# A change to a kernel

A Trainium2 kernel in Tile for eight cores. Each change is traced through the code before it is run; then its result is given, and at the end why.

## The inputs

From the reference program:

~~~python
D_MODEL = 1024
BATCH = 1
SEQ = 256
DEPTH = 1
GRID_W = 64
CTX_LEN = 256
HGRN_HEADS = 4
HGRN_DK = 128
HGRN_DV = 128
HGRN_W = HGRN_HEADS * HGRN_DK
GLA_HEADS = 4
GLA_DK = 64
GLA_DV = 128
GLA_WK = GLA_HEADS * GLA_DK
GLA_WV = GLA_HEADS * GLA_DV
GLA_GATE_RANK = 16
GLA_GATE_NORMALIZER = 16.0
CHUNK = 64
IN_SIZES = (HGRN_W, HGRN_W, HGRN_W, HGRN_W, HGRN_W,
            GLA_WK, GLA_WK, GLA_WV, GLA_GATE_RANK, GLA_GATE_RANK, GLA_WV,
            D_MODEL, D_MODEL)
IN_DIM = sum(IN_SIZES)
N_EXPERTS = 32
TOP_K = 4
D_EXPERT = 1024
SWIGLU_LIMIT = 7.0
SWIGLU_ALPHA = 1.702
MOE_BLOCK = 256
NORM_EPS = 1e-6
kernel_name = "hybrid_hgrn2_gla_moe_prefix_dit"
_drawn_inputs = setup_float32
def setup_float32(seed: int = 0) -> dict:
    key = jax.random.key(0)
    ks = jax.random.split(key, 27)
    nrm = lambda k, shape, s: jax.random.normal(k, shape, jnp.float32) * s
    gain = lambda k, shape: 1.0 + 0.02 * jax.random.normal(k, shape, jnp.float32)
    D, E, F = D_MODEL, N_EXPERTS, D_EXPERT
    return {
        "x": nrm(ks[0], (BATCH, SEQ, D), 1.0),
        "c": nrm(ks[1], (BATCH, D), 1.0),
        "ctx": nrm(ks[2], (BATCH, CTX_LEN, D), 1.0),
        "c_ctx": nrm(ks[3], (D,), 1.0),
        "w_ada": nrm(ks[4], (DEPTH, D, 6 * D), 0.5 * D ** -0.5),
        "b_ada": nrm(ks[5], (DEPTH, 6 * D), 0.01),
        "g_pre_mix": gain(ks[6], (DEPTH, D)),
        "g_post_mix": gain(ks[7], (DEPTH, D)),
        "g_pre_ffn": gain(ks[8], (DEPTH, D)),
        "g_post_ffn": gain(ks[9], (DEPTH, D)),
        "w_in": nrm(ks[10], (DEPTH, D, IN_DIM), D ** -0.5),
        "hgrn_lb": nrm(ks[11], (DEPTH + 1, 2, HGRN_W), 0.1),
        "hgrn_norm_w": gain(ks[12], (DEPTH, HGRN_DV)),
        "gla_gk_w2": nrm(ks[13], (DEPTH, 2, GLA_GATE_RANK, GLA_WK), GLA_GATE_RANK ** -0.5),
        "gla_gk_b": nrm(ks[14], (DEPTH, 2, GLA_WK), 0.1),
        "gla_norm_w": gain(ks[15], (DEPTH, GLA_DV)),
        "w_up_a": nrm(ks[16], (DEPTH, HGRN_W, D), HGRN_W ** -0.5),
        "w_up_b": nrm(ks[17], (DEPTH, GLA_WV, D), GLA_WV ** -0.5),
        "w_o": nrm(ks[18], (DEPTH, D, D), D ** -0.5),
        "w_router": nrm(ks[19], (DEPTH, D, E), D ** -0.5),
        "b_router": nrm(ks[20], (DEPTH, E), 0.01),
        "w_gate": nrm(ks[21], (DEPTH, E, D, F), D ** -0.5),
        "b_gate": nrm(ks[22], (DEPTH, E, F), 0.01),
        "w_up": nrm(ks[23], (DEPTH, E, D, F), D ** -0.5),
        "b_up": nrm(ks[24], (DEPTH, E, F), 0.01),
        "w_down": nrm(ks[25], (DEPTH, E, F, D), F ** -0.5),
        "b_down": nrm(ks[26], (DEPTH, E, D), 0.01),
    }
def setup_float32(seed=0):
    import zlib
    import numpy as np
    out = dict(_drawn_inputs(seed))
    spreads = {}
    factors = {'g_post_mix': 4.354,
     'g_post_ffn': 8.0,
     'hgrn_norm_w': 7.767,
     'gla_norm_w': 4.674,
     'b_router': 2.9,
     'b_gate': 8.0,
     'b_up': 8.0,
     'b_down': 8.0}
    for name, (base, spread) in spreads.items():
        noise = np.random.default_rng([zlib.crc32(name.encode()), seed]).standard_normal(out[name].shape)
        drawn = base * np.exp(spread * noise) if base else spread * noise
        out[name] = __import__('jax').numpy.asarray(drawn.astype(out[name].dtype))
    for name, factor in factors.items():
        out[name] = (out[name] * factor).astype(out[name].dtype)
    return out
def setup_inputs():
    return {k: jnp.asarray(v).astype(jnp.bfloat16) for k, v in setup_float32(0).items()}
~~~

## The kernel

This version passes the check below. Parts that the changes do not touch are left out, as marked.

~~~python
import numpy as np
import concourse.bass as bass
import concourse.tile as tile
from concourse import mybir
F32 = mybir.dt.float32
F16 = mybir.dt.float16
BF = mybir.dt.bfloat16
U16 = mybir.dt.uint16
I32 = mybir.dt.int32
AF = mybir.ActivationFunctionType
OP = mybir.AluOpType
AX = mybir.AxisListType
P = 128
EPS = 1e-6
CAP = 128
GROUPS = [list(range(8))]
def input_shard_spec():
    k = ("core_a", "core_b", "hbm")
    e = (None, k, None, None)
    b = (None, k, None)
    return {
        "w_gate": e, "w_up": e, "w_down": e, "b_gate": b, "b_up": b, "b_down": b,
        "w_up_a": (None, None, k), "w_up_b": (None, None, k), "w_o": b,
    }
def _consts():
    p = np.arange(P)[:, None]
    q = np.arange(P)[None, :]
    f32 = [np.eye(P)]
    f32.append(((p // 64 == q // 64) & (p % 16 == q % 16)) * 1.0)
    f32 += [np.where(p < 64, 1.0, -1.0), np.where(p < 64, -1.0, 1.0), np.where(p < 64, 0.0, -1.0), np.where(p < 64, 1.0, 0.0)]
    f16 = [np.eye(P), (p < q) * 1.0, np.broadcast_to(q - 1000.0, (P, P))]
    for ql in range(2):
        f16.append((np.arange(32)[None, :] == ql * 16 + p % 16) * 1.0)
    f16.append(np.concatenate([np.repeat(np.eye(4), P, axis=1), np.zeros((28, 4 * P)), np.ones((1, 4 * P)), np.zeros((P - 33, 4 * P))]))
    same = p // 64 == q // 64
    msk = [same & (p <= q)] * 4 + [same & (p >= q)] * 4
    cat = lambda l, d: np.ascontiguousarray(np.concatenate(l, axis=1).astype(d))
    return cat(f32, np.float32), cat(f16, np.float16), cat([m * 1 for m in msk], np.uint16)
class Arena:
    def __init__(self, pool, base, end):
        self.pool, self.at, self.end = pool, base, end
    def __call__(self, name, shape, dt, at=None):
        n = int(np.prod(shape[1:])) * SZ[dt]
        n = (n + 31) // 32 * 32
        if at is None:
            at = self.at
            self.at += n
        assert at + n <= self.end, (name, at, n, self.end)
        return self.pool.tile(shape, dt, name=name, tag=name, offset=at)
SZ = {F32: 4, F16: 2, BF: 2, U16: 2, I32: 4}
def kernel(tc, ins, outs):
    nc = tc.nc
    V, A, T, G, S = nc.vector, nc.scalar, nc.tensor, nc.gpsimd, nc.sync
# ... lines 54 to 56 left out
    SYNC = mybir.DependencyInfo(mybir.DependencyClass.Sync, mybir.DependencyReason.DATA)
    with tc.sbuf_pool(name="sb", bufs=1) as sb, tc.psum_pool(name="ps", bufs=1) as pp, tc.manual_schedule():
        SLOT = 16384
        NS = 10
        XB = NS * SLOT + 11 * 1024 + 512
        hi = Arena(sb, NS * SLOT, XB)
        xa = Arena(sb, XB, 212800)
        lo = Arena(sb, 5 * SLOT, 8 * SLOT)
        lo2 = Arena(sb, 8 * SLOT, NS * SLOT)
        pcount = [0]
        def ps(shape, dt, bank, name=None):
            pcount[0] += 1
            nm = name or f"ps{pcount[0]}"
            return pp.tile(shape, dt, name=nm, tag=nm, offset=bank * 2048)
        def after(ins_, dep):
            tc.add_manual_dep(ins_.ins, dep.ins.name, SYNC, reason="order")
        cc, blocks = [None], []
        def open_(outs_, n):
            blocks.append(tc.collective(replica_groups=GROUPS, shared_outs=[o[:] for o in outs_], sems=n))
            cc[0] = blocks[-1].__enter__()
        def close():
            blocks.pop().__exit__(None, None, None)
        ctb = hi("ctb", [P, 260], F32)
        idf, blk = ctb[:, 0:128], ctb[:, 128:256]
        s_, ns_, nb_, fm_ = (ctb[:, 256 + k : 257 + k] for k in range(4))
        cth = hi("cth", [P, 960], F16)
        idh, tri, iot = cth[:, 0:128], cth[:, 128:256], cth[:, 256:384]
        selR = [cth[:, 384 + 32 * k : 416 + 32 * k] for k in range(2)]
        sel4 = cth[0:4, 448:960].rearrange("p (e n) -> p e n", e=4)
        ones = hi("ones", [P, P], F32)
        oneh = hi("oneh", [P, P], F16)
        idb = hi("idb", [P, P], BF)
        epst = hi("epst", [P, 1], F32)
        vc = lo("vc", [16, P], BF)
        v1 = lo("v1", [56, P], BF)
        v2 = lo("v2", [P, P], BF)
        xt = lo("xt", [P, 4, 1024], BF)
        wada1 = lo("wada1", [P, 8, 256], BF)
        SCR = lo.at
        scr = lo("scr", [P, 1024], BF)
        scr2 = lo("scr2", [P, 1024], BF)
        dg = lo("dg", [P, 2, 4, P], F16)
        ma1 = hi("ma1", [P, 8, 4], F32)
        open_([ma1], 1)
        A.preload_act_table_set("natural_log_exp_and_others")
        pids = S.partition_id()
        pidg = G.partition_id()
        A.dma_start(out=vc[0:8, :], in_=ins["c"][0].rearrange("(k p) -> k p", p=P))
        A.dma_start(out=vc[8:16, :], in_=ins["c_ctx"].rearrange("(k p) -> k p", p=P))
        A.dma_start(out=ctb[:], in_=ctab[:, :])
        wav = ins["w_ada"][0].rearrange("(k p) f -> p k f", p=P)
        S.dma_start(out=wada1[:], in_=wav[:, :, bass.ds(pids * 256, 256)])
        A.dma_start(out=xt[:, 0:2, :], in_=ins["ctx"][0].rearrange("(t p) d -> p t d", p=P))
        S.dma_start(out=v1[8:56, :], in_=ins["b_ada"][0].rearrange("(k p) -> k p", p=P))
        S.dma_start(out=v1[0:8, :], in_=ins["g_pre_mix"][0].rearrange("(k p) -> k p", p=P))
        A.dma_start(out=xt[:, 2:4, :], in_=ins["x"][0].rearrange("(t p) d -> p t d", p=P))
        V.memset(epst[:], EPS)
        V.memset(v2[:], 0.0)
        wiv = ins["w_in"][0].rearrange("(k p) f -> p k f", p=P)
        def pair(dst, lo_, width, reg, n):
            return [S.dma_start(out=dst(d), in_=wiv[:, :, bass.ds(reg + (lo_ + d * width), n)]) for d in range(2)]
        wz = lo("wz", [P, 8, 2, 64], BF)
        w2 = lo("w2", [64, P], BF)
        wg = lo("wg", [P, 8, 2, P], BF)
        wq = lo("wq", [P, 8, P], BF)
        wv = lo("wv", [P, 8, 2, 128], BF)
        wog = lo("wog", [P, 8, P], BF)
        wmg = lo("wmg", [P, 8, 2, 128], BF)
        wada2 = lo("wada2", [P, 8, 512], BF)
        G.memset(w2[:], 0.0)
        G.memset(wg[:], 0.0)
        V.memset(ones[:], 1.0)
        V.memset(oneh[:], 1.0)
        G.dma_start(out=w2[32:48, 0:32], in_=ins["gla_gk_w2"][0, 0][:, bass.ds(pidg * 32, 32)])
        G.dma_start(out=w2[48:64, 64:96], in_=ins["gla_gk_w2"][0, 1][:, bass.ds(pidg * 32, 32)])
        G.dma_start(out=v2[32:34, :].rearrange("l (d c) -> l d c", d=2), in_=ins["hgrn_lb"][:, :, bass.ds(pidg * 64, 64)])
        G.dma_start(
            out=v2[34:35, :].rearrange("l (d c) -> l d c", d=2)[:, :, 0:32],
            in_=ins["gla_gk_b"][0:1, :, bass.ds(pidg * 32, 32)],
        )
        HF = lo2.at
        hf = lo2("hf", [P, 8, 256], F32)
        hT = lo2("hT", [P, 8, 512], F16)
        hL = lo2("hL", [P, 8, 256], F16)
        V.tensor_copy(idb[:], idf)
        pc_ = ps([P, 16], BF, 0)
        T.transpose(pc_[:], vc[:], idb[0:16, 0:16])
        ce = hi("ce", [P, 16], F32)
        cf = hi("cf", [P, 16], F32)
        cT = hi("cT", [P, 2, 2, 8], F16)
        A.activation(ce[:], pc_[:], AF.Exp, scale=-1.0)
        V.tensor_scalar(ce[:], ce[:], 1.0, None, OP.add)
        V.reciprocal(ce[:], ce[:])
        V.tensor_tensor(cf[:], pc_[:], ce[:], OP.mult)
# ... lines 151 to 157 left out
        V.tensor_copy(md1[:], pm1[:, :, 0])
        V.tensor_tensor(md1[:], md1[:], pm1[:, :, 1], OP.add)
        def send(i, dst, src, **kw):
            return cc[0].remote_dma_broadcast_einops(kw.pop("view", dst), src, remote_sem=cc[0].sems[i], **kw)
        def recv(i, dst, inc):
            cc[0].wait_inc(cc[0].sems[i], inc, acquire=[dst])
# ... lines 164 to 169 left out
        v1b = lo("v1b", [26, P], BF)
        mk = xa("mk", [P, 2, 4, P], U16)
        late = [S.dma_start(out=wg[:, :, 1, 32:64], in_=wiv[:, :, 3584:3616])]
        late += pair(lambda d: wg[:, :, d, 0:32], 2560, 256, pids * 32, 32)
# ... lines 174 to 179 left out
        G.dma_start(out=cth[:], in_=ctab16[:, :])
        G.dma_start(out=mk[:], in_=ctabm[:, :].rearrange("p (d c i) -> p d c i", d=2, c=4))
        for r, nm in ((0, "g_post_mix"), (8, "g_pre_ffn"), (16, "g_post_ffn")):
            G.dma_start(out=v1b[r : r + 8, :], in_=ins[nm][0].rearrange("(k p) -> k p", p=P))
        G.dma_start(out=v1b[24:25, :], in_=ins["hgrn_norm_w"][:, :])
        G.dma_start(out=v1b[25:26, :], in_=ins["gla_norm_w"][:, :])
        slots = []
        loads = []
        def load(e, m, at, paced=True):
            w = sb.tile([P, 8, 1024], BF, name=f"ew{len(slots)}", tag=f"ew{len(slots)}", offset=at)
            src = ins[("w_gate", "w_up", "w_down")[m]][0, e].rearrange("(k p) f -> p k f", p=P)
            for q in range(8):
                d = S.dma_start(out=w[:, q : q + 1, :], in_=src[:, q : q + 1, :])
                if paced:
                    after(d, loads[-4] if len(loads) >= 4 else late[8 + len(loads)])
                    loads.append(d)
            slots.append(w)
            return w
        xw = Arena(sb, 212800 - 7168, 212800)
        wup = xw("wup", [P, 8, 128], BF)
        wo = xw("wo", [P, 1024], BF)
        S.dma_start(out=wup[:, 0:4, :], in_=ins["w_up_a"][0].rearrange("(k p) f -> p k f", p=P))
        S.dma_start(out=wup[:, 4:8, :], in_=ins["w_up_b"][0].rearrange("(k p) f -> p k f", p=P))
        S.dma_start(out=wo[:], in_=ins["w_o"][0])
        xs = xw("xs", [P, 256], BF)
        for b in range(2):
            for q in range(4):
                S.dma_start(out=xs[b * 64 + q * 16 : b * 64 + q * 16 + 16, :], in_=ins["x"][0, bass.ds(pids * 16 + 128 * b, 16), q * 256 : q * 256 + 256])
        wrt = xw("wrt", [P, 8, 32], BF)
        S.dma_start(out=wrt[:], in_=ins["w_router"][0].rearrange("(k p) e -> p k e", p=P))
        brt = xw("brt", [32, 32], BF)
        S.dma_start(out=brt[:], in_=ins["b_router"][0:1, :].broadcast_to([32, 32]))
        ws = [load(i // 3, i % 3, i * SLOT) for i in range(5)]
        wrf = xw("wrf", [P, 8, 32], F32)
        ssq = hi("ssq", [P, 4], F32)
        rst = hi("rst", [P, 4], F32)
        for t in range(4):
            if t % 2 == 0:
                A.activation(scr[:], xt[:, t, :], AF.Square, accum_out=ssq[:, t : t + 1])
            else:
                V.scalar_tensor_tensor(scr2[:], xt[:, t, :], 1.0, xt[:, t, :], OP.mult, OP.mult, accum_out=ssq[:, t : t + 1])
        A.activation(rst[:], ssq[:], AF.Ln, scale=1.0 / 1024, bias=epst[:])
        A.activation(rst[:], rst[:], AF.Exp, scale=-0.5)
        rh = hi("rh", [P, 4], F16)
        rl = hi("rl", [P, 4], F32)
        V.tensor_copy(rh[:], rst[:])
        V.tensor_tensor(rl[:], rst[:], rh[:], OP.subtract)
        for t in (2, 3, 0, 1):
            A.activation(dg[:, 0, t, :], idf, AF.Copy, scale=rst[:, t : t + 1])
            V.tensor_scalar(dg[:, 1, t, :], idf, rl[:, t : t + 1], None, OP.mult)
        pv1 = ps([P, 56], BF, 2)
        T.transpose(pv1[:], v1[:], idb[0:56, 0:56])
        vec1 = hi("vec1", [P, 56], F32)
# ... lines 233 to 240 left out
        mav = ma1[:].rearrange("p r (j w) -> p w (r j)", j=2)
        V.tensor_tensor(ab[:, 1], mav[:, :, 0:8], bada[:, 0:8].unsqueeze(1).broadcast_to([P, 2, 8]), OP.add)
        V.tensor_tensor(t1[:], mav[:, :, 8:16], bada[:, 8:16].unsqueeze(1).broadcast_to([P, 2, 8]), OP.add)
        V.scalar_tensor_tensor(ab[:, 0], t1[:], 1.0, vec1[:, 0:8].unsqueeze(1).broadcast_to([P, 2, 8]), OP.add, OP.mult)
        G.tensor_copy(wg[:, :, :, 64:96], wg[:, :, :, 0:32])
        G.tensor_copy(wq[:, :, 64:128], wq[:, :, 0:64])
        for k in range(8):
            pt = ps([P, 512], F32, (k + 4) % 8)
            for t in (2, 3, 0, 1):
                for l_ in range(2):
                    T.matmul(pt[:, t * 128 : (t + 1) * 128], lhsT=xt[:, t, k * 128 : (k + 1) * 128], rhs=dg[:, l_, t, :], start=l_ == 0, stop=l_ == 1)
            A.activation(hf[:, k, :], pt[:, 256:512], AF.Identity, scale=ab[:, 0, 0, k : k + 1], bias=ab[:, 1, 0, k : k + 1])
            V.tensor_scalar(hT[:, k, 0:256], pt[:, 0:256], ab[:, 0, 1, k : k + 1], ab[:, 1, 1, k : k + 1], OP.mult, OP.add)
            (G if k % 2 else V).tensor_copy(hT[:, k, 256:512], hf[:, k, :])
        for k in range(0, 8, 2):
            G.tensor_tensor(hL[:, k : k + 2, :], hf[:, k : k + 2, :], hT[:, k : k + 2, 256:512], OP.subtract)
# ... lines 257 to 262 left out
        V.tensor_tensor(lb[:, 0:1], vec2[:, 1:2], vec2[:, 0:1], OP.subtract)
        A.activation(lb[:, 0:1], lb[:, 0:1], AF.Exp)
        V.tensor_scalar(lb[:, 0:1], lb[:, 0:1], 1.0, None, OP.add)
        V.reciprocal(lb[:, 1:2], lb[:, 0:1])
        V.tensor_scalar(lb[:, 2:3], lb[:, 1:2], -1.0, 1.0, OP.mult, OP.add)
        V.tensor_scalar(lb[:, 3:4], lb[:, 1:2], 1.0, None, OP.subtract)
        lb0, oml, nom = lb[:, 1:2], lb[:, 2:3], lb[:, 3:4]
        gkb = vec2[:, 2:3]
        ngkb = hi("ngkb", [P, 1], F32)
        V.tensor_scalar(ngkb[:], gkb, -1.0, None, OP.mult)
        gk16 = hi("gk16", [P, 1], F32)
        V.tensor_scalar(gk16[:], gkb, 1.0 / 16, None, OP.mult)
        def proj(psl, w, movs):
            n = 8 * len(movs)
            for i in range(n):
                T.matmul(psl, lhsT=w(i % 8), rhs=movs[i // 8](i % 8), start=i == 0, stop=i == n - 1)
        allt = lambda k: hT[:, k, :]
        xtok = lambda k: hT[:, k, 256:512]
        xlow = lambda k: hL[:, k, :]
        vsb = xa("vsb", [P, 4, 256], F16)
        def proj_v(half):
            pv = ps([P, 2, 256], F32, 5 + half)
            for t2 in range(2):
                t = half * 2 + t2
                n = 16 if half else 8
                for i in range(n):
                    st = hL[:, i % 8, t2 * 128 : (t2 + 1) * 128] if i >= 8 else hT[:, i, t * 128 : (t + 1) * 128]
                    T.matmul(pv[:, t2, :], lhsT=st, rhs=wv[:, i % 8].rearrange("p d c -> p (d c)"), start=i == 0, stop=i == n - 1)
            return pv
# ... lines 292 to 294 left out
        proj(pz[:], lambda k: wz[:, k].rearrange("p d c -> p (d c)"), [allt])
        rT = lo("rT", [64, 512], F16, at=SCR)
        A.copy(rT[32:64, :], pgk[32:64, :])
        pgg = ps([P, 512], F32, 3)
        T.matmul(pgg[:], lhsT=w2[32:64, :], rhs=rT[32:64, :], start=True, stop=True)
        pq = ps([P, 2, 256], F32, 4)
        proj(pq[:, 0, :], lambda k: wq[:, k, :], [xtok, xlow])
        proj(pq[:, 1, :], lambda k: wg[:, k, 0, :], [xtok, xlow])
        pv0 = proj_v(0)
        pv1_ = proj_v(1)
        ws.append(load(1, 2, 5 * SLOT))
        pm2 = ps([P, 4, 2], F32, 7)
        for j in range(4):
            for k in range(8):
                T.matmul(pm2[:, j], lhsT=wada2[:, k, j * 128 : (j + 1) * 128], rhs=cT[:, :, 0, k], start=k == 0, stop=k == 7)
        G_ = xa("G_", [P, 2, 512], F32)
        CU = xa("CU", [P, 2, 512], F32)
        KEY = xa("KEY", [P, 2, 512], F32)
        QT = xa("QT", [P, 2, 256], F32)
        EA = xa.at
        ea, eb, la, tn = (xa(n, [P, 512], F32) for n in ("ea", "eb", "la", "tn"))
        one512 = xa("one512", [P, 512], BF)
        V.memset(one512[:], 1.0)
        AA = G_
        A.activation(ea[:], pz[:], AF.Exp, scale=-1.0)
        A.activation(eb[:], pgg[:], AF.Exp, scale=-1.0, bias=ngkb[:])
        V.tensor_scalar(ea[:], ea[:], 1e30, None, OP.min)
        V.tensor_scalar(eb[:], eb[:], 1e30, None, OP.min)
        A.activation(la[:], ea[:], AF.Ln, bias=1.0)
        A.activation(ea[:], ea[:], AF.Ln, scale=lb0, bias=1.0)
        A.activation(eb[:], eb[:], AF.Ln, bias=1.0)
        A.activation(tn[:], pgg[:], AF.Identity, scale=1.0 / 16, bias=gk16[:])
        V.tensor_tensor(G_[:, 0, :], ea[:], la[:], OP.subtract)
        A.activation(la[:], la[:], AF.Exp, scale=-1.0)
        G.tensor_scalar(KEY[:, 0, :], la[:], nom, oml, OP.mult, OP.add)
        V.tensor_tensor_scan(CU[:, 0, :], one512[:], G_[:, 0, :], 0.0, OP.mult, OP.add)
# ... lines 331 to 343 left out
        RM = xa.at
# ... lines 345 to 348 left out
        BD = hi("BD", [P, 2, 5], F32)
        G.tensor_copy(BD[:], CU[:, :, 255:512:64])
        RS = hi("RS", [P, 2, 4], F32)
        RE = hi("RE", [P, 2, 4], F32)
# ... lines 353 to 357 left out
        XS = hi("XS", [P, 2, 4], F32)
        XE = hi("XE", [P, 2, 4], F32)
        DC = hi("DC", [P, 2, 4], F32)
# ... lines 361 to 373 left out
        A.activation(kA[:], rm[:], AF.Exp, scale=ns_)
        A.activation(XE[:], XE[:], AF.Exp, scale=ns_)
        A.activation(qA[:], rm[:], AF.Exp, scale=s_)
        A.activation(XS[:], XS[:], AF.Exp, scale=s_)
        A.activation(DC[:], DC[:], AF.Exp)
        A.copy(vsb[:, 0:2, :], pv0[:])
        A.copy(vsb[:, 2:4, :], pv1_[:])
        V.tensor_tensor(kA[:], kA[:], KEY[:, :, 256:512], OP.mult)
        V.tensor_tensor(v4(kE[:]), v4(kA[:]), bc(XE), OP.mult)
# ... lines 383 to 386 left out
        V.tensor_copy(md2[:], pm2[:, :, 0])
        V.tensor_tensor(md2[:], md2[:], pm2[:, :, 1], OP.add)
        pkt = [ps([P, 4, P], F16, 2), ps([P, 4, P], F16, 7)]
        kT = lo2("kT", [P, 8, P], F16)
# ... lines 391 to 393 left out
        recv(0, ma2[:], inc)
        G.tensor_copy(wrf[:], wrt[:])
        pss = [ps([P, 2, 2, P], F32, d) for d in range(2)]
        def turn(i, src):
            for u in range(2):
                for t in range(2):
                    T.transpose(pkt[i][:, u * 2 + t, :], src[:, u, t * 128 : (t + 1) * 128], idh)
            A.copy(kT[:, 4 - 4 * i : 8 - 4 * i], pkt[i][:])
        turn(1, kct)
        turn(0, kE)
        for d in range(2):
            for u in range(2):
                for t in range(2):
                    r = slice(d * 64, d * 64 + 64)
                    cs = slice(t * 128, t * 128 + 128)
                    T.matmul(pss[d][:, u, t, :], lhsT=kA[r, u, cs], rhs=qA[r, u, cs], start=True, stop=True)
        for d in range(2):
            V.copy_predicated(sm[:, d], mk[:, d], pss[d][:].rearrange("p u t i -> p (u t) i"))
        pkv = [ps([P, 2, 2, P], F32, 4 + par) for par in range(2)]
        for u in range(2):
            for t in range(2):
                for par in range(2):
                    r = slice(par * 64, par * 64 + 64)
                    T.matmul(pkv[par][:, u, t, :], lhsT=kT[r, 4 + u * 2 + t, :], rhs=vsb[r, 2 + t, u * 128 : (u + 1) * 128], start=True, stop=True)
        psc = ps([P, 2, P], F32, 3)
        for u in range(2):
# ... lines 420 to 423 left out
        vec3 = hi("vec3", [P, 26], F32)
        A.copy(vec3[:], pv3[:])
        mo = hi("mo", [P, 32], F32)
        G.tensor_tensor(mo[:], ma2[:].rearrange("p r f -> p (r f)"), bada[:, 16:48], OP.add)
        vv = hi("vv", [P, 4, 2, 4], F32)
        qh = lambda ap: ap.rearrange("p (q h) -> p h q", h=2)
        G.tensor_tensor(vv[:, 0], qh(mo[:, 0:8]), qh(vec3[:, 0:8]), OP.mult)
        G.tensor_scalar(vv[:, 1], qh(mo[:, 16:24]), 1.0, None, OP.add)
        G.tensor_tensor(vv[:, 1], vv[:, 1], qh(vec3[:, 8:16]), OP.mult)
        G.tensor_copy(vv[:, 2], qh(mo[:, 8:16]))
        G.tensor_tensor(vv[:, 3], qh(mo[:, 24:32]), qh(vec3[:, 16:24]), OP.mult)
        vlh = xa("vlh", [P, 8, 2, 4, 16], F32, at=EA + 4096)
        for b in range(2):
            G.tensor_copy(vlh[:, :, b], vv[:].rearrange("p v h q -> p (v h) q").unsqueeze(3).broadcast_to([P, 8, 4, 16]))
        pg1 = ps([P, 256], F32, 2, name="pg1")
        proj(pg1[:], lambda k: wog[:, k, :], [xtok, xlow])
        ST = lo2("ST", [P, 2, 4, P], F16)
        V.tensor_copy(ST[0:64, :, 0, :], psc[0:64])
        V.tensor_copy(ST[64:128, :, 3, :], psc[64:128])
        for step in range(3):
            for u in range(2):
                c = step
                V.scalar_tensor_tensor(
                    ST[0:64, u, c + 1, :], ST[0:64, u, c, :], DC[0:64, u, c : c + 1], pkv[c % 2][0:64, u, c // 2, :], OP.mult, OP.add
                )
                c = 3 - step
                V.scalar_tensor_tensor(
                    ST[64:128, u, c - 1, :], ST[64:128, u, c, :], DC[64:128, u, c : c + 1], pkv[c % 2][64:128, u, c // 2, :], OP.mult, OP.add
                )
        po = ps([P, 2, 256], F32, 6)
        osn = xa("osn", [P, 8, 2, 2, 16], F32, at=RM)
        gv4 = lambda ap: ap.rearrange("p (b s t) -> p s b t", b=2, s=8)
        for u in range(2):
            for t in range(2):
                o_ = po[:, u, t * 128 : (t + 1) * 128]
                vv_ = vsb[:, 2 + t, u * 128 : (u + 1) * 128]
                T.matmul(o_, lhsT=vv_, rhs=sm[:, 0, u * 2 + t, :], start=True, stop=False)
                T.matmul(o_, lhsT=vv_, rhs=sm[:, 1, u * 2 + t, :], start=False, stop=True)
                for c2 in range(2):
                    c = t * 2 + c2
                    T.matmul(
                        po[:, u, c * 64 : c * 64 + 64], lhsT=ST[:, u, c, :], rhs=qS[:, u, c * 64 : c * 64 + 64], start=False, stop=True,
                        skip_group_check=True,
                    )
        ge = xa("ge", [P, 3, 256], F32, at=EA)
        def sig(dst, src):
            A.activation(dst, src, AF.Exp, scale=-1.0)
            A.activation(dst, dst, AF.Ln, bias=1.0)
            A.activation(dst, dst, AF.Exp, scale=-1.0)
        sig(ge[:, 2, :], pg1[:])
        V.tensor_tensor(gsn[:], gv4(ge[:, 2, :]), gv4(pg1[:]), OP.mult)
        inc1 = send(1, grc[:], gsn[:].rearrange("p s b t -> p s (b t)"), rearrange="R p S f -> S p R f")
        V.tensor_copy(osn[:, :, 0], gv4(po[:, 0, :]))
        A.copy(osn[:, :, 1], gv4(po[:, 1, :]))
        inc = send(2, orc[:], osn[:].rearrange("p s u b t -> p s (u b t)"), rearrange="R p S f -> S p R f")
        recv(1, grc[:], inc1)
        recv(2, orc[:], inc)
        close()
        pg0 = ps([P, 2, 256], F32, 0)
        for d in range(2):
            proj(pg0[:, d, :], lambda k: wmg[:, k, d, :], [xtok])
        sig(ge[:, 0:2, :], pg0[:])
        sgT = ge[:, 0:2, :]
        ws.append(load(2, 0, 6 * SLOT))
        ws.append(load(2, 1, 7 * SLOT))
        vbc = hi("vbc", [P, 4, 256], F32)
        gt1g, sc2g, sh2, gt2g = (vbc[:, i, :] for i in range(4))
        mx = Arena(sb, HF, HF + 20 * 1024)
        mx2 = Arena(sb, HF + 24 * 1024, HF + 31 * 1024)
        roA = mx("roA", [P, 8, 256], F16)
        mrc = mx("mrc", [P, 2, 1024], F16)
        open_([roA, mrc], 2)
        ov = orc[:].rearrange("p (h s) (u t) -> p h s u t", s=2, u=2)
        om = mx("om", [P, 2, 4, 32], F32)
        uht = lambda ap: ap.rearrange("p h u t -> p u h t")
        V.tensor_tensor(om[:], uht(ov[:, :, 0]), uht(ov[:, :, 1]), OP.add)
        osq = mx("osq", [P, 256], F32)
        omf = om[:].rearrange("p u h t -> p (u h t)")
        A.activation(osq[:], omf, AF.Square)
        pss_ = ps([P, 256], F32, 0)
        T.matmul(pss_[:], lhsT=ones[:], rhs=osq[:], start=True, stop=True)
        rr = mx("rr", [P, 256], F32)
        A.activation(rr[:], pss_[:], AF.Ln, scale=1.0 / 128, bias=epst[:])
        A.activation(rr[:], rr[:], AF.Exp, scale=-0.5)
        gv = grc[:].rearrange("p (h u) t -> p u h t", u=2)
        for u in range(2):
            V.scalar_tensor_tensor(om[:, u], om[:, u], vec3[:, 24 + u : 25 + u], gv[:, u], OP.mult, OP.mult)
        ro = mx("ro", [P, 256], F16)
        V.tensor_tensor(ro[:], omf, rr[:], OP.mult)
        recv(0, roA[:], send(0, roA[:], ro[:], repeat="R p f -> S p R f"))
        xm = Arena(sb, XB + 4096, 212800)
        b4 = xm("b4", [P, 3, 1024], BF)
        selb = xm("selb", [P, 4, P], BF)
        V.memset(b4[:], 0.0)
        V.memset(b4[32:33, 1, :], 1.0)
        for i, nm in enumerate(("b_gate", "b_up", "b_down")):
            G.dma_start(out=b4[0:4, i, :], in_=ins[nm][0])
        G.tensor_copy(selb[:].rearrange("p e n -> p (e n)"), cth[:, 448:960])
        pvv = [ps([P, 4, 128], F32, 2), ps([P, 4, 128], F32, 3)]
        for i in range(8):
            T.matmul(pvv[i // 4][:, i % 4, :], lhsT=vlh[:, i].rearrange("p b q t -> p (b q t)"), rhs=idf, start=True, stop=True)
        for i in range(2):
            A.copy(vbc[:, 2 * i : 2 * i + 2, :].rearrange("p v f -> p (v f)"), pvv[i][:].rearrange("p a f -> p (a f)"))
        py = ps([P, 2, 256], F32, 1)
        for u in range(2):
            for h in range(4):
                i = u * 4 + h
                T.matmul(
                    py[:, u, :].rearrange("p (b r t) -> p r b t", b=2, r=8), lhsT=wup[:, i, :],
                    rhs=roA[:, :, i * 32 : i * 32 + 32].rearrange("p r (b t) -> p r b t", b=2), start=h == 0, stop=h == 3,
                )
        yg = mx("yg", [P, 2, 256], F32)
        zT = mx("zT", [P, 256], F16)
        for b in range(2):
            bs = slice(b * 128, b * 128 + 128)
            V.tensor_tensor(yg[:, :, bs], sgT[:, :, bs], py[:, :, bs], OP.mult)
            V.tensor_tensor(zT[:, bs], yg[:, 0, bs], yg[:, 1, bs], OP.add)
        msn = mx("msn", [P, 2, 1024], F16)
        for b in range(2):
            for h in range(2):
                pm = ps([P, 512], F32, 4 + b * 2 + h)
                T.matmul(pm[:], lhsT=zT[:, b * 128 : (b + 1) * 128], rhs=wo[:, h * 512 : (h + 1) * 512], start=True, stop=True)
                (V.tensor_copy if h else A.copy)(msn[:, b, h * 512 : (h + 1) * 512], pm[:])
        def reduce8(dst_bank, i, src, dst):
            recv(i, dst[:], send(i, dst[:], src[:], rearrange="R (S t) b f -> S (R t) b f"))
            pr_ = ps([P, 256], F32, dst_bank)
            for j in range(4):
                b, qh = j // 2, j % 2
                for ql in range(2):
                    q = qh * 2 + ql
                    T.matmul(pr_[32 * j : 32 * j + 32, :], lhsT=selR[ql], rhs=dst[:, b, q * 256 : q * 256 + 256], start=ql == 0, stop=ql == 1)
            return pr_
        def rstd(src, name, bank, arena):
            sq = arena(name + "q", [P, 256], F32)
            ss = arena(name + "s", [P, 1], F32)
            A.activation(sq[:], src, AF.Square, accum_out=ss[:])
            p_ = ps([P, 1], F32, bank)
            T.matmul(p_[:], lhsT=blk, rhs=ss[:], start=True, stop=True)
            r_ = arena(name + "r", [P, 1], F32)
            A.activation(r_[:], p_[:], AF.Ln, scale=1.0 / 1024, bias=epst[:])
            A.activation(r_[:], r_[:], AF.Exp, scale=-0.5)
            return r_[:]
        pmr = reduce8(6, 1, msn, mrc)
        close()
        htok = xm("htok", [P, 2, 1024], F16, at=XB)
        Wm = xm("Wm", [P, 2, 4], F32)
        M = xm("M", [P, 2, 4], F16)
        open_([htok, Wm, M], 3)
        r1 = rstd(pmr[:], "r1", 7, mx2)
        mg = mx2("mg", [P, 256], F32)
        V.tensor_tensor(mg[:], pmr[:], gt1g, OP.mult)
        x1 = hi("x1", [P, 256], F32)
        V.scalar_tensor_tensor(x1[:], mg[:], r1, xs[:], OP.mult, OP.add)
        r2 = rstd(x1[:], "r2", 0, mx2)
        V.tensor_tensor(mg[:], x1[:], sc2g, OP.mult)
        h2 = mx2("h2", [P, 256], F32)
        V.scalar_tensor_tensor(h2[:], mg[:], r2, sh2, OP.mult, OP.add)
        h2h = mx2("h2h", [P, 256], F16)
        A.copy(h2h[:], h2[:])
        inch = send(
            0, htok[:], h2h[:].rearrange_multi_partition("(c t) f -> c t f", t=16), view=htok[:].rearrange("p b (q f) -> p (b q) f", q=4),
            repeat="R c t f -> S (R t) c f",
        )
        pht = ps([P, 2, P], F32, 1)
        for c in range(2):
            T.transpose(pht[:, c, :], h2[:, c * 128 : (c + 1) * 128], idf)
        hTr = mx2("hTr", [P, 2, 4, 2, 16], F32)
        for c in range(2):
            (V.tensor_copy if c else A.copy)(hTr[:, c].rearrange("p q b t -> p b q t"), pht[:, c].rearrange("p (b q t) -> p b q t", b=2, q=4))
        plg = ps([32, 32], F32, 2)
        for k in range(8):
            q, c = k // 2, k % 2
            T.matmul(
                plg[:], lhsT=hTr[:, c, q].rearrange("p b t -> p (b t)"), rhs=wrf[:, k, :], start=k == 0, stop=k == 7
            )
        lg = mx2("lg", [32, 32], F32)
        V.tensor_tensor(lg[:], plg[:], brt[:], OP.add)
        m8 = mx2("m8", [32, 8], F32)
        V.max(m8[:], lg[:])
        msk = mx2("msk", [32, 32], F16)
        V.tensor_scalar(msk[:], lg[:], m8[:, 3:4], None, OP.is_ge)
        incm = send(2, M[:], msk[:].rearrange_multi_partition("(b t) e -> b t e", b=2), rearrange="R b t (S e) -> S (R t) b e")
        nm = mx2("nm", [32, 1], F32)
        V.tensor_scalar(nm[:], m8[:, 0:1], -1.0, None, OP.mult)
        ex = mx2("ex", [32, 32], F32)
        A.activation(ex[:], lg[:], AF.Exp, bias=nm[:])
        wts = mx2("wts", [32, 32], F32)
        sm_ = mx2("sm_", [32, 1], F32)
        V.scalar_tensor_tensor(wts[:], lg[:], m8[:, 3:4], ex[:], OP.is_ge, OP.mult, accum_out=sm_[:])
        V.reciprocal(sm_[:], sm_[:])
        V.tensor_scalar(wts[:], wts[:], sm_[:], None, OP.mult)
        incw = send(1, Wm[:], wts[:].rearrange_multi_partition("(b t) e -> b t e", b=2), rearrange="R b t (S e) -> S (R t) b e")
        pA = [ps([P, 4, CAP], F32, 4 + i, name=f"pA{i}") for i in range(2)]
        pgu = [ps([P, 4, CAP], F32, 6 + i, name=f"pgu{i}") for i in range(2)]
        flat = lambda p_: p_[:].rearrange("p a n -> p (a n)")
        pG = [ps([P, 4, CAP], F32, i, name=f"pG{i}") for i in range(2)]
        for p_ in pgu + pA + pG:
            A.activation(flat(p_), cth[:, 0:512], AF.Copy, scale=0.0)
        recv(0, htok[:], inch)
        recv(2, M[:], incm)
# ... lines 624 to 627 left out
        ppos = ps([P, 3, 4], F32, 3)
        T.matmul(ppos[:, 2, :], lhsT=oneh[:], rhs=M[:, 0, :], start=True, stop=False)
        T.matmul(ppos[:, 2, :], lhsT=oneh[:], rhs=M[:, 1, :], start=False, stop=True)
        T.matmul(ppos[:, 0, :], lhsT=tri, rhs=M[:, 0, :], start=True, stop=True)
        T.matmul(ppos[:, 1, :], lhsT=tri, rhs=M[:, 1, :], start=True, stop=False)
        T.matmul(ppos[:, 1, :], lhsT=oneh[:], rhs=M[:, 0, :], start=False, stop=True)
        cnt = xm("cnt", [1, 8], I32)
        cmx = xm("cmx", [1, 1], F32)
        pos = xm("pos", [P, 2, 4], F32)
        Sx = xm("Sx", [P, 4, 2, CAP], BF)
        V.tensor_scalar(cnt[:, 0:4], ppos[0:1, 2, :], 1.0, float(CAP), OP.max, OP.min)
        V.scalar_tensor_tensor(pos[:], M[:], -1000.0, ppos[:, 0:2, :], OP.mult, OP.add)
        def places(e):
            for b in range(2):
                V.tensor_scalar(Sx[:, e, b, :], iot, pos[:, b, e : e + 1], None, OP.is_equal)
        places(0)
        V.tensor_reduce(cmx[:], ppos[0:1, 2, :], AX.X, OP.max)
# ... lines 645 to 649 left out
        def count(e):
            n_e = T.value_load(cnt[0:1, e : e + 1], min_val=1, max_val=CAP)
            regs[e] = T.shape_register(e)
            T.move_shape([regs[e]], [[(1, n_e)]])
            for eng, rg in ((V, vregs), (A, aregs)):
                m_e = eng.value_load(cnt[0:1, e : e + 1], min_val=1, max_val=CAP)
                rg[e] = eng.shape_register(e)
                eng.move_shape([rg[e]], [[(1, m_e), (CAP, 2)]])
        SGMAX = float(1.0 / (1.0 + np.exp(-1.702 * 7.0)))
# ... lines 659 to 667 left out
        def gather(e, pg, sh):
            for h in range(2):
                for k in range(4):
                    for b in range(2):
                        d0 = (h * 4 + k) * 128
                        T.matmul(sh(pg[h][:, k, :]), lhsT=htok[:, b, d0 : d0 + 128], rhs=sh(Sx[:, e, b, :]), start=b == 0, stop=b == 1)
                (V.tensor_copy if h else A.copy)(xg[e][:, h * 4 : h * 4 + 4, :], pg[h][:])
        def weights(es, pw):
            for e in es:
                for b in range(2):
                    T.matmul(pw[:, e : e + 1], lhsT=Sx[:, e, b, :], rhs=Wh[:, b, e : e + 1], start=b == 0, stop=b == 1)
            V.tensor_copy(wn[:, es[0] : es[-1] + 1], pw[:, es[0] : es[-1] + 1])
        def lists(es, pt_):
            for e in es:
                for b in range(2):
                    T.matmul(pt_[:, (e - es[0]) * 2 + b, :], lhsT=Sx[:, e, b, :], rhs=idh, start=True, stop=True)
            A.copy(Px[:, es[0] : es[-1] + 1].rearrange("p e b n -> p (e b) n"), pt_[:, 0 : 2 * len(es)])
        same = lambda ap: ap
        later = []
        def flush():
            while later:
                later.pop(0)()
        def gate_up(e, fp, sh):
            pg = pgu[fp % 2][:].rearrange("p (j f) n -> p j f n", j=2)
            wj = ws[e * 3 : e * 3 + 2]
            for f2 in range(2):
                fs = slice((fp * 2 + f2) * 128, (fp * 2 + f2 + 1) * 128)
                for j in range(2):
                    T.matmul(sh(pg[:, j, f2, :]), lhsT=b4[:, j, fs], rhs=sh(selb[:, e, :]), start=True, stop=False)
                    for k in range(8):
                        T.matmul(sh(pg[:, j, f2, :]), lhsT=wj[j][:, k, fs], rhs=sh(xg[e][:, k, :]), start=False, stop=k == 7)
            gm, uc, sg, tt = (tmp[fp % 2][:, i] for i in range(4))
            va, vv_ = (lambda ap: ap.shape_from_register(aregs[e])), (lambda ap: ap.shape_from_register(vregs[e]))
            if sh is same:
                va = vv_ = same
            A.activation(va(sg), va(pg[:, 0]), AF.Sigmoid, scale=1.702)
            V.tensor_scalar(vv_(gm), vv_(pg[:, 0]), 7.0, None, OP.min)
            V.tensor_scalar(vv_(uc), vv_(pg[:, 1]), 8.0, -6.0, OP.min, OP.max)
            V.tensor_tensor(tt, uc, gm, OP.mult)
            flush()
            later.append(lambda: V.scalar_tensor_tensor(act[e % 2][:, fp * 2 : fp * 2 + 2, :], sg, SGMAX, tt, OP.min, OP.mult))
            if sh is same or fp == 3 or e == 3:
                flush()
        def evac_y(e):
            y = yw[e % 2]
            A.activation(y[:, 0:512], flat(pA[0]), AF.Copy, scale=wn[:, e : e + 1])
            V.tensor_scalar(y[:, 512:1024], flat(pA[1]), wn[:, e : e + 1], None, OP.mult)
        def down_T(e, sh):
            wd = ws[e * 3 + 2]
            for d in range(8):
                o_ = sh(pA[d // 4][:, d % 4, :])
                T.matmul(o_, lhsT=b4[:, 2, d * 128 : d * 128 + 128], rhs=sh(selb[:, e, :]), start=True, stop=False)
                for f in range(8):
                    T.matmul(o_, lhsT=wd[:, f, d * 128 : d * 128 + 128], rhs=sh(act[e % 2][:, f, :]), start=False, stop=f == 7)
            A.copy(yT[:, 0:4, :], pA[0][:])
            V.tensor_copy(yT[:, 4:8, :], pA[1][:])
        def turn_y(e):
            for d in range(8):
                T.matmul(pA[d // 4][:, d % 4, :], lhsT=yT[:, d, :], rhs=idh, start=True, stop=True)
            evac_y(e)
        def down(e):
            wd = ws[e * 3 + 2]
            for h in range(2):
                T.matmul(flat(pA[h]), lhsT=sel4[:, e, :], rhs=b4[0:4, 2, h * 512 : (h + 1) * 512], start=True, stop=False)
            for f in range(8):
                for h in range(2):
                    T.matmul(flat(pA[h]), lhsT=act[e % 2][:, f, :], rhs=wd[:, f, h * 512 : (h + 1) * 512], start=False, stop=f == 7)
            evac_y(e)
        pac = []
        def combine(e, first):
            for h in range(2):
                for b in range(2):
                    T.matmul(
                        pac[b * 2 + h][:], lhsT=Px[:, e, b, :], rhs=yw[e % 2][:, h * 512 : (h + 1) * 512], start=first, stop=True,
                        skip_group_check=True,
                    )
# ... lines 744 to 789 left out
        def evac_f():
            for b in range(2):
                for h in range(2):
                    (V.tensor_copy if h else A.copy)(fsn[:, b, h * 512 : (h + 1) * 512], pac[b * 2 + h][:])
# ... lines 794 to 824 left out
        A.dma_start(out=out[0, 128:256, :], in_=oall[:, 1, :])
~~~

## The check

Each version is built for the chip and then run in the instruction-level simulator with its race detector on. The run must end, and the outputs must be finite and agree with the reference within bounds. A version can fail by a data race, a semaphore race, a deadlock, NaN or inf, wrong values, a read of memory that it has not written, or a refusal by the build. The simulator fills memory that was never written with NaN and refuses most reads of bytes that still belong to an earlier tile. Tile gives a tile its slot at its first write; tiles of one tag take their slots in the order in which the code first writes them, while other ready work may be reordered; a deadlock over slots is found when the kernel is built. The race detector takes semaphore waits and drains, with what follows from them, as order. Queue order serves between TensorE's matmuls and transposes, except in the row-tile case below; on another engine it does not order a compute instruction's write after an earlier compute instruction's read, whatever the distance. It also counts as data races, when nothing orders them, two engines on one PSUM bank and 32-partition quadrant, reads included; two matmuls from different row tiles of one tiling mode into one bank and quadrant; and two Pool instructions in which different Q7 cores both read or both write the same 16 partitions, the cores being counted from each operand's start partition. A wait on an engine's compute instruction covers its earlier compute instructions. Most reads of SBUF or PSUM bytes last written under another tensor's name are refused, padding included.

## Change 1, to the kernel above

~~~diff
--- before.py
+++ after.py
@@ -28,6 +28,8 @@
     f32 = [np.eye(P)]
     f32.append(((p // 64 == q // 64) & (p % 16 == q % 16)) * 1.0)
     f32 += [np.where(p < 64, 1.0, -1.0), np.where(p < 64, -1.0, 1.0), np.where(p < 64, 0.0, -1.0), np.where(p < 64, 1.0, 0.0)]
+    j32 = np.arange(32)[None, :]
+    f32.append(((p // 64 == j32 // 16) & (p % 16 == j32 % 16)) * 1.0)
     f16 = [np.eye(P), (p < q) * 1.0, np.broadcast_to(q - 1000.0, (P, P))]
     for ql in range(2):
         f16.append((np.arange(32)[None, :] == ql * 16 + p % 16) * 1.0)
@@ -76,14 +78,15 @@
             cc[0] = blocks[-1].__enter__()
         def close():
             blocks.pop().__exit__(None, None, None)
-        ctb = hi("ctb", [P, 260], F32)
+        ctb = hi("ctb", [P, 292], F32)
         idf, blk = ctb[:, 0:128], ctb[:, 128:256]
         s_, ns_, nb_, fm_ = (ctb[:, 256 + k : 257 + k] for k in range(4))
+        sel32 = ctb[:, 260:292]
         cth = hi("cth", [P, 960], F16)
         idh, tri, iot = cth[:, 0:128], cth[:, 128:256], cth[:, 256:384]
         selR = [cth[:, 384 + 32 * k : 416 + 32 * k] for k in range(2)]
         sel4 = cth[0:4, 448:960].rearrange("p (e n) -> p e n", e=4)
-        ones = hi("ones", [P, P], F32)
+        oneb = hi("oneb", [P, P], BF)
         oneh = hi("oneh", [P, P], F16)
         idb = hi("idb", [P, P], BF)
         epst = hi("epst", [P, 1], F32)
@@ -125,7 +128,7 @@
         wada2 = lo("wada2", [P, 8, 512], BF)
         G.memset(w2[:], 0.0)
         G.memset(wg[:], 0.0)
-        V.memset(ones[:], 1.0)
+        V.memset(oneb[:], 1.0)
         V.memset(oneh[:], 1.0)
         G.dma_start(out=w2[32:48, 0:32], in_=ins["gla_gk_w2"][0, 0][:, bass.ds(pidg * 32, 32)])
         G.dma_start(out=w2[48:64, 64:96], in_=ins["gla_gk_w2"][0, 1][:, bass.ds(pidg * 32, 32)])
@@ -195,7 +198,7 @@
                     loads.append(d)
             slots.append(w)
             return w
-        xw = Arena(sb, 212800 - 7168, 212800)
+        xw = Arena(sb, 212800 - 7424, 212800)
         wup = xw("wup", [P, 8, 128], BF)
         wo = xw("wo", [P, 1024], BF)
         S.dma_start(out=wup[:, 0:4, :], in_=ins["w_up_a"][0].rearrange("(k p) f -> p k f", p=P))
@@ -211,6 +214,7 @@
         S.dma_start(out=brt[:], in_=ins["b_router"][0:1, :].broadcast_to([32, 32]))
         ws = [load(i // 3, i % 3, i * SLOT) for i in range(5)]
         wrf = xw("wrf", [P, 8, 32], F32)
+        wrp = xw("wrp", [P, 8, 32], F32)
         ssq = hi("ssq", [P, 4], F32)
         rst = hi("rst", [P, 4], F32)
         for t in range(4):
@@ -486,6 +490,10 @@
         sgT = ge[:, 0:2, :]
         ws.append(load(2, 0, 6 * SLOT))
         ws.append(load(2, 1, 7 * SLOT))
+        G.tensor_tensor(
+            wrp[:].rearrange("p (q h) e -> p h q e", h=2), wrf[:].rearrange("p (q h) e -> p h q e", h=2),
+            vv[:, 1].unsqueeze(3).broadcast_to([P, 2, 4, 32]), OP.mult,
+        )
         vbc = hi("vbc", [P, 4, 256], F32)
         gt1g, sc2g, sh2, gt2g = (vbc[:, i, :] for i in range(4))
         mx = Arena(sb, HF, HF + 20 * 1024)
@@ -497,11 +505,11 @@
         om = mx("om", [P, 2, 4, 32], F32)
         uht = lambda ap: ap.rearrange("p h u t -> p u h t")
         V.tensor_tensor(om[:], uht(ov[:, :, 0]), uht(ov[:, :, 1]), OP.add)
-        osq = mx("osq", [P, 256], F32)
+        osq = mx("osq", [P, 256], BF)
         omf = om[:].rearrange("p u h t -> p (u h t)")
         A.activation(osq[:], omf, AF.Square)
         pss_ = ps([P, 256], F32, 0)
-        T.matmul(pss_[:], lhsT=ones[:], rhs=osq[:], start=True, stop=True)
+        T.matmul(pss_[:], lhsT=oneb[:], rhs=osq[:], start=True, stop=True)
         rr = mx("rr", [P, 256], F32)
         A.activation(rr[:], pss_[:], AF.Ln, scale=1.0 / 128, bias=epst[:])
         A.activation(rr[:], rr[:], AF.Exp, scale=-0.5)
@@ -522,6 +530,11 @@
         pvv = [ps([P, 4, 128], F32, 2), ps([P, 4, 128], F32, 3)]
         for i in range(8):
             T.matmul(pvv[i // 4][:, i % 4, :], lhsT=vlh[:, i].rearrange("p b q t -> p (b q t)"), rhs=idf, start=True, stop=True)
+        pcs = ps([32, 32], F32, 0)
+        for k in range(8):
+            T.matmul(pcs[:], lhsT=vlh[:, 4 + k % 2, :, k // 2, :], rhs=wrf[:, k, :], start=k == 0, stop=k == 7)
+        cst = hi("cst", [32, 32], F32)
+        V.tensor_tensor(cst[:], pcs[:], brt[:], OP.add)
         for i in range(2):
             A.copy(vbc[:, 2 * i : 2 * i + 2, :].rearrange("p v f -> p (v f)"), pvv[i][:].rearrange("p a f -> p (a f)"))
         py = ps([P, 2, 256], F32, 1)
@@ -574,30 +587,36 @@
         V.tensor_tensor(mg[:], pmr[:], gt1g, OP.mult)
         x1 = hi("x1", [P, 256], F32)
         V.scalar_tensor_tensor(x1[:], mg[:], r1, xs[:], OP.mult, OP.add)
-        r2 = rstd(x1[:], "r2", 0, mx2)
+        sq2 = mx2("sq2", [P, 256], F32)
+        ss2 = mx2("ss2", [P, 1], F32)
+        A.activation(sq2[:], x1[:], AF.Square, accum_out=ss2[:])
+        pht = ps([P, 2, P], F32, 1)
+        for c in range(2):
+            T.transpose(pht[:, c, :], x1[:, c * 128 : (c + 1) * 128], idf)
         V.tensor_tensor(mg[:], x1[:], sc2g, OP.mult)
+        pr2 = ps([P, 2], F32, 0)
+        T.matmul(pr2[:, 0:1], lhsT=blk, rhs=ss2[:], start=True, stop=True)
+        T.matmul(pr2[0:32, 1:2], lhsT=sel32, rhs=ss2[:], start=True, stop=True)
+        hTr = mx2("hTr", [P, 2, 4, 2, 16], F32)
+        V.tensor_copy(hTr[:].rearrange("p c q b t -> p c b q t"), pht[:].rearrange("p c (b q t) -> p c b q t", b=2, q=4))
+        r2 = mx2("r2", [P, 2], F32)
+        for c, n in ((0, P), (1, 32)):
+            A.activation(r2[0:n, c : c + 1], pr2[0:n, c : c + 1], AF.Ln, scale=1.0 / 1024, bias=epst[0:n])
+            A.activation(r2[0:n, c : c + 1], r2[0:n, c : c + 1], AF.Exp, scale=-0.5)
+        plg = ps([32, 32], F32, 2)
+        for k in range(8):
+            q, c = k // 2, k % 2
+            T.matmul(plg[:], lhsT=hTr[:, c, q].rearrange("p b t -> p (b t)"), rhs=wrp[:, k, :], start=k == 0, stop=k == 7)
         h2 = mx2("h2", [P, 256], F32)
-        V.scalar_tensor_tensor(h2[:], mg[:], r2, sh2, OP.mult, OP.add)
+        V.scalar_tensor_tensor(h2[:], mg[:], r2[:, 0:1], sh2, OP.mult, OP.add)
         h2h = mx2("h2h", [P, 256], F16)
         A.copy(h2h[:], h2[:])
         inch = send(
             0, htok[:], h2h[:].rearrange_multi_partition("(c t) f -> c t f", t=16), view=htok[:].rearrange("p b (q f) -> p (b q) f", q=4),
             repeat="R c t f -> S (R t) c f",
         )
-        pht = ps([P, 2, P], F32, 1)
-        for c in range(2):
-            T.transpose(pht[:, c, :], h2[:, c * 128 : (c + 1) * 128], idf)
-        hTr = mx2("hTr", [P, 2, 4, 2, 16], F32)
-        for c in range(2):
-            (V.tensor_copy if c else A.copy)(hTr[:, c].rearrange("p q b t -> p b q t"), pht[:, c].rearrange("p (b q t) -> p b q t", b=2, q=4))
-        plg = ps([32, 32], F32, 2)
-        for k in range(8):
-            q, c = k // 2, k % 2
-            T.matmul(
-                plg[:], lhsT=hTr[:, c, q].rearrange("p b t -> p (b t)"), rhs=wrf[:, k, :], start=k == 0, stop=k == 7
-            )
         lg = mx2("lg", [32, 32], F32)
-        V.tensor_tensor(lg[:], plg[:], brt[:], OP.add)
+        V.scalar_tensor_tensor(lg[:], plg[:], r2[0:32, 1:2], cst[:], OP.mult, OP.add)
         m8 = mx2("m8", [32, 8], F32)
         V.max(m8[:], lg[:])
         msk = mx2("msk", [32, 32], F16)
~~~

### Trace

1. Diff, hunk by hunk.
 - `_consts`: one more [128,32] f32 block.
 - `ctb` 260 → 292 columns, `sel32 = ctb[:, 260:292]`; `ones` F32 becomes `oneb` BF, its memset too.
 - `xw` base 212800-7168 → 212800-7424; new `wrp` [P,8,32] F32.
 - Pool multiply `wrp = wrf * vv[:, 1]`.
 - `osq` BF; the `pss_` matmul takes `oneb`.
 - New `pcs` [32,32] on bank 0; `cst` in `hi`.
 - The second norm is inlined: `sq2`, `ss2`, `pr2` on bank 0, `r2` [P,2]; `pht` (bank 1) now transposes `x1`; one copy writes `hTr`; `plg` (bank 2) uses `wrp`.
 - `h2` scalar is `r2[:, 0:1]`; `lg` = `plg * r2[0:32, 1:2] + cst`.
 - No semaphore index changes.

2. Constant widths: 128 + 128 + 4·1 + 32 = 292, matching `ctb`. `p` is [128,1] and `j32` [1,32], so the block broadcasts to [128,32]. `sel32` fills from the same `ctb` DMA. The declaration of `ctab` is left out.

3. `hi` space: `ctb` grows by 32·4 = 128 bytes, `ones` → `oneb` drops 512 → 256, and `cst` adds 128. Net 128 - 256 + 128 = 0, so the end of `hi` is unmoved and its assertion holds as before. A read of `ones` in left-out lines would fail; the only printed one is replaced.

4. `xw` space: 2048 (`wup`) + 2048 (`wo`) + 512 (`xs`) + 512 (`wrt`) + 64 (`brt`) + 1024 (`wrf`) + 1024 (`wrp`) = 7232, within 7424. The base is 205376.
 Does the lower base cut into `xa`? `XB` = 163840 + 11264 + 512 = 175616. Printed bump allocations: `mk` 2048, `vsb` 2048, `G_`, `CU`, `KEY` 12288, `QT` 2048, `ea` to `tn` 8192, `one512` 1024, total 27648, so 203264. `osn` at `RM` adds 2048: 205312, 64 bytes below 205376. Allocations in left-out lines cannot be counted; the printed ones fit, and the new base looks fitted to that edge.

5. `mx2`: `sq2` 1024 and `ss2` 32 replace the helper's tiles of equal size, `r2` pads to 32, the rest is only reordered. Total: 1088 (`r1`) + 1024 (`mg`) + 1056 + 32 + 1024 + 1024 + 512 + about 544 = 6304, under 7168. `mx` only shrinks; `roA` and `mrc` precede `osq`, so shared addresses hold.

6. Pool multiply. `wrp` as "p h q e" has three free dims, [2,4,32]; the `vv[:, 1]` operand broadcasts over e. All three are SBUF, so Pool may read them. `wrf` is written by `G.tensor_copy(wrf[:], wrt[:])`, `vv[:, 1]` by Pool earlier. Could Q7 cores collide? Every operand starts at partition 0, so each core keeps its own 16 partitions. k = 2q+h; `vv` was stored by `qh` with the same split, so `wrp[:, k]` gets the scale for features k·128+p. Correct.

7. `osq` BF: all terms are squares, so bf16 rounding of about 2^-9 averages down over 128 terms. Accumulation is in F32 PSUM and the activation has no accumulator output. Both matmul operands are BF. Small error.

8. `pcs`: lhsT `vlh[:, 4 + k % 2, :, k // 2, :]`. `vlh`'s index is (v h), so v=2 (`sh2`) is 4+h. k=0: 4, q 0; k=3: 5, q 1; k=7: 5, q 3. Right shift vector, the same for all 32 (b,t) columns. The slice is [P,2,16] with step 64 between b, which cannot be flattened. Is a two-free-dim stationary operand refused? The Trainium skill's SBUF page describes operands as start plus step/count pairs of a 4-D layout, with partitions from dim 0 alone, which this keeps; the builder's own shape check is not shown. Small residual risk.
 Are the bytes live? `vlh` spans 198144 to 202240; `b4` and `selb` end at 186880. `pvv` reads the same tile just above.

9. Bank 0 sequence: `pss_` (read by the `Ln` into `rr`), `pcs` (read by `V.tensor_tensor(cst...)`), `pr2` (read by ScalarE), then `pG[0]` (ScalarE write). Each is a separate tile at one offset, so Tile orders the first write after the prior readers, across engines. `cst` reads one PSUM tensor and SBUF `brt`: legal. `cst` is written long before `lg`.

10. `pr2`: column 0 gets `blk` over 128 partitions, column 1 gets `sel32` over 0–31, both with start. The second clears bits in quadrant 0 of the bank, not data, and column 0's group is finished. Math: `sel32[p,m]` keeps p//64 = m//16 and p%16 = m%16; p = b·64+q·16+t, m = b·16+t, so it sums four q for each token. `r2` reads `[0:n]` only; rows 32–127 of column 1 are neither written nor read.

11. `pht` on bank 1 follows `py`, which VectorE read for `yg`. `x1` is written before the transposes, F32 into F32. The single copy: `hTr` viewed "p c b q t" has steps 128, 16, 32, 1 with counts 2, 2, 4, 16, four free dims, none mergeable. Before, each c used three. Too many? The 4-D layout holds four step/count pairs with partition count carried separately, so `tensor_copy` should fit; the 3-D limit named on the scalar-operands page belongs to `s3s3d3_tt`. The PSUM source is contiguous. Not fully certain, but supported.
 Later `pG[1]`'s ScalarE write must follow this VectorE read; tile tracking orders it.

12. Logits: `hTr[p,c,q,b,t]` is `x1` feature q·256+c·128+p, k = 2q+c. Thus `plg` = Σ x1·scale·w, and r2·that + (sh2·w + bias) equals the former logits up to fp32 rounding. `lg` has one PSUM tensor, one SBUF tensor and an SBUF scalar, all from partition 0: legal. `x1` values are moderate, so there is no cancellation trouble.

13. Queue cycles: PE does transposes, `pr2` (needs ScalarE `ss2`), `plg` (needs VectorE `hTr`); VectorE does `mg`, `hTr`, `h2` (needs ScalarE `r2`), `lg`; ScalarE does `sq2`, `r2`, `h2h`. No wait points backwards. `send(0)` and `recv(0)` keep their pairing; `incm`, `incw` also.

14. Forecast: no fault found. The riskiest new access is the four-dim `hTr` copy, closed by the 4-D operand layout, then the strided `vlh` stationary operand; either could only turn into a build refusal. Left-out allocations in `xa` leave a little doubt. A pass is expected.

Verdict before the run: it passes the check (chance of passing: 80 in 100).

### Result

The version was refused by the build.

~~~text
AssertionError: matmul: the stationary operand (lhsT) lowers to [[1024, 128], [64, 2], [1, 16]], which must be a [K, M] pattern with exactly one free dimension (got 3 dims including the partition dim); slice or rearrange lhsT so its free dims merge (the compiler back end: "RHS AP can only have one free dimension")
~~~

## Trying a fix

Step 8 raised this refusal as a residual risk. In the message, `[1024, 128]` is `vlh`'s partition pair; `[64, 2]` and `[1, 16]` are b and t, unmergeable because b steps over four q blocks. The repair needs 32 shift columns per k that lower to one free dimension; other printed stationary operands merge.

~~~diff
--- before.py
+++ after.py
@@ -531,7 +531,9 @@
         for i in range(8):
             T.matmul(pvv[i // 4][:, i % 4, :], lhsT=vlh[:, i].rearrange("p b q t -> p (b q t)"), rhs=idf, start=True, stop=True)
+        shs = mx("shs", [P, 8, 32], F32)
+        G.tensor_copy(shs[:].rearrange("p (q h) n -> p h q n", h=2), vv[:, 2].unsqueeze(3).broadcast_to([P, 2, 4, 32]))
         pcs = ps([32, 32], F32, 0)
         for k in range(8):
-            T.matmul(pcs[:], lhsT=vlh[:, 4 + k % 2, :, k // 2, :], rhs=wrf[:, k, :], start=k == 0, stop=k == 7)
+            T.matmul(pcs[:], lhsT=shs[:, k, :], rhs=wrf[:, k, :], start=k == 0, stop=k == 7)
         cst = hi("cst", [32, 32], F32)
         V.tensor_tensor(cst[:], pcs[:], brt[:], OP.add)
~~~

`shs[:, k, :]` is one contiguous run of 32, holding the shift of k = 2q+h. The copy repeats the view that the `wrp` multiply uses. `mx` grows from 17920 to 18944 bytes, under 20480, and `roA` and `mrc` stay put. Pool's copy waits for nothing that follows `pcs`. The main risk is a hidden second refusal, most likely the `hTr` copy with four free dimensions, which the first message came before. Chance of passing: 66 in 100.

The patched version passed the check.

The run confirms the repair for the check: `shs[:, k, :]` is accepted and the feared refusal of the four-dim `hTr` copy did not come; the patched version was not run on a chip. It cures the fault, adds no order beyond what the new tile needs, and keeps the change whole. It gives up one Pool copy and 1024 bytes of `mx`. Regrouping `vlh` instead would disturb `pvv`, which uses its b, q, t order.

## Why change 1 failed

The deciding rule is the builder's own, given in the message: for a matmul like this one, without `perf_mode=DoubleRow`, a stationary operand is a `[K, M]` pattern with one free dimension, so its free dims have to merge. Two dims of more than one element, like b and t here, merge only if the outer step equals the inner count times the inner step. Before the change, every printed `lhsT` met this, and `vlh` itself was used as one only over its whole contiguous b, q, t run.

On a chip. The build refuses this version, so no program exists and nothing reaches a chip.

The trace in hindsight. Step 8 went wrong. It reached the deciding fact, "step 64 between b, which cannot be flattened", and asked whether such a stationary operand is refused. It then let the question go with "a 4-D layout ... which this keeps" and "Small residual risk". That general layout does not settle what the builder accepts for `lhsT`.

The printed code held a clue. The kernel's other printed `lhsT` operands come down to one free dim, several through an explicit merge such as `vlh[:, i].rearrange("p b q t -> p (b q t)")` or `wz[:, k].rearrange("p d c -> p (d c)")`. A moving operand, `roA[...]` viewed as "p r b t", keeps more than one. The new `lhsT` alone broke that pattern.

Step 14 ranked the four-dim `hTr` copy above this operand as the riskiest. The patched version keeps that copy unchanged and passes.

To carry over. When a change gives a matmul without `perf_mode=DoubleRow` a new sliced `lhsT`, write out its step and count pairs and check that the free dims merge into one; the builder refuses the operand otherwise, even where the same tile serves as `lhsT` in another slice.
